# A change to a kernel

A Trainium2 kernel in Tile. Each change is traced through the code before it is run; then its result is given, and at the end why.

## The inputs

From the reference program:

~~~python
D_MODEL = 1024
BATCH = 1
SEQ = 512
DEPTH = 1
PLE_DIM = 256
NORM_EPS = 1e-6
DA_HEADS = 4
DA_HEAD_DIM = 64
DA_V_DIM = 2 * DA_HEAD_DIM
DA_QK = DA_HEADS * 2 * DA_HEAD_DIM
DA_WIDTH = DA_HEADS * DA_V_DIM
DA_IN_WIDTH = 2 * DA_QK + DA_WIDTH
ROPE_THETA = 500000.0
ROT_DIM = DA_HEAD_DIM // 4
Q_BLOCK = 128
RW_HEAD = 64
RW_WIDTH = D_MODEL - DA_WIDTH
RW_HEADS = RW_WIDTH // RW_HEAD
DECAY_LORA = 64
AAA_LORA = 64
GATE_LORA = 128
RW_IN_WIDTH = 3 * RW_WIDTH + DECAY_LORA + AAA_LORA + GATE_LORA
RW_GN_EPS = 64e-5
IN_WIDTH = DA_IN_WIDTH + RW_IN_WIDTH
PEER_HEADS = 8
N_KEYS = 128
N_EXPERTS = N_KEYS * N_KEYS
PEER_TOPK = 16
PEER_QDIM = 256
PEER_HALF = PEER_QDIM // 2
TOKEN_BLOCK = 128
kernel_name = "hymba_diffattn_rwkv7_peer_block"
~~~

The reference program's inputs, by name, type and shape:

~~~text
x: float32 [1, 512, 1024]
p: float32 [1, 1, 512, 256]
positions: int32 [1, 512]
norm_mix_g: float32 [1, 1024]
w_in: float32 [1, 1024, 3328]
lam_q1: float32 [1, 64]
lam_k1: float32 [1, 64]
lam_q2: float32 [1, 64]
lam_k2: float32 [1, 64]
da_subln_g: float32 [1, 128]
rw_mu: float32 [1, 1792]
rw_w0: float32 [1, 512]
rw_w_up: float32 [1, 64, 512]
rw_a0: float32 [1, 512]
rw_a_up: float32 [1, 64, 512]
rw_g_up: float32 [1, 128, 512]
rw_k_k: float32 [1, 512]
rw_k_a: float32 [1, 512]
rw_r_k: float32 [1, 8, 64]
rw_ln_g: float32 [1, 512]
rw_ln_b: float32 [1, 512]
w_out: float32 [1, 1024, 1024]
norm_ffn_g: float32 [1, 1024]
peer_w_q: float32 [1, 1024, 2048]
peer_sub_keys: float32 [1, 8, 2, 128, 128]
peer_u: float32 [1, 16384, 1024]
peer_v: float32 [1, 16384, 1024]
norm_ple_g: float32 [1, 1024]
ple_gate_w: float32 [1, 1024, 1024]
ple_proj_w: float32 [1, 256, 1024]
norm_final_g: float32 [1024]
~~~

## The kernel

This version passes the check below. Parts that the changes do not touch are left out, as marked.

~~~python
import math
from contextlib import ExitStack
import numpy as np
import concourse.bass as bass
import concourse.tile as tile
from concourse import mybir
F32 = mybir.dt.float32
F32R = mybir.dt.float32r
F16 = mybir.dt.float16
I32 = mybir.dt.int32
U32 = mybir.dt.uint32
AF = mybir.ActivationFunctionType
OP = mybir.AluOpType
AX = mybir.AxisListType
PSUM = bass.MemoryType.PSUM
T = 512
D = 1024
NB = 4
KC = 8
RW0 = 1536
LORA0 = 3072
NEG = -3.0e38
MASK = -2.0 ** 127
EPS = 1e-6
LAM_INIT = 0.8 - 0.6 * math.exp(-0.3 * 0)
# ... lines 26 to 32 stand in the diff
STEPS = 4
DA0 = (1, (0,))
PLE0 = (0, 1, 2, 3, 4, 5, 6, 7)
PLE1 = (1, (0,))
# ... lines 37 to 42 stand in the diff
        self.dbg = dbg or {}
        self.flip = 0
    def debug(self, name, src, dst=None):
        if name in self.dbg:
            self.nc.sync.dma_start(self.a[name] if dst is None else dst, src)
    def setup(self, base, wp):
        nc = self.nc
        self.wp = wp
        self.ident = base.tile([128, 128], F32, name="ident")
        nc.gpsimd.memset(self.ident, 1.0)
        nc.gpsimd.affine_select(self.ident, self.ident, pattern=[[1, 128]], base=0, channel_multiplier=-1,
# ... lines 54 to 56 left out
    def pool(self, ctx, name, bufs=1, **kw):
        if kw.get("space") != bass.MemoryType.DRAM:
            kw["reuse_waits"] = "tile"
        return ctx.enter_context(self.tc.tile_pool(name=name, bufs=bufs, **kw))
# ... lines 61 to 78 left out
    def rstd(self, pool, ss, n, eps, cols=1, name="rs"):
# ... lines 80 to 87 left out
    def rms(self, r, ss):
        nc = self.nc
        nc.scalar.activation(r, ss, AF.Sqrt, bias=self.eps, scale=1.0 / D)
        nc.vector.reciprocal(r, r)
    def split_later(self, hi, lo, src, eng=None, g=None):
        nc = self.nc
        eng = eng or nc.vector
        if g is not None and eng is nc.gpsimd:
            eng.tensor_scalar(src, src, g, None, op0=OP.mult)
            g = None
        self.last_hi = nc.scalar.activation(hi, src, AF.Copy, **({} if g is None else {"scale": g}))
        def rest():
            if g is None:
                self.last_lo = eng.tensor_tensor(lo, src, hi.bitcast(F32), op=OP.subtract)
            else:
                self.last_lo = eng.scalar_tensor_tensor(lo, src, g, hi.bitcast(F32), op0=OP.mult, op1=OP.subtract)
# ... lines 104 to 106 left out
    def transpose_split(self, psum, xn, hi, lo, t0=0, k_to=0, tag="tp"):
        nc = self.nc
        nk = xn.shape[1] // 128
        for k0 in range(0, nk, 4):
            kn = min(4, nk - k0)
            ps = psum.tile([128, 4, 128], F32, name="tps", tag=tag)
            for k in range(kn):
                nc.tensor.transpose(ps[:, k, :], xn[:, (k0 + k) * 128:(k0 + k + 1) * 128], self.ident)
            d = slice(k_to + k0, k_to + k0 + kn)
            self.split(hi[:, d, t0:t0 + 128], lo[:, d, t0:t0 + 128], ps[:, :kn, :])
    def fetch(self, src, pattern=None):
        raw = self.wp.tile([128, D], F32, name="wraw", tag="raw", bufs=3)
        n = 1
        for x in src.shape[1:]:
            n *= x
        self.nc.sync.dma_start(raw[:, :n] if len(src.shape) == 2 else
                               raw[:, :n].rearrange("p (k n) -> p k n", k=src.shape[1]), src)
        return raw[:, :n]
    def halves_of(self, n):
        whi = self.wp.tile([128, D], F32R, name="whi", tag="hi", bufs=2)
        wlo = self.wp.tile([128, D], F32R, name="wlo", tag="lo", bufs=2)
        return whi[:, :n], wlo[:, :n]
    def halves(self, raw, eng=None):
        whi, wlo = self.halves_of(raw.shape[1])
        self.split(whi, wlo, raw, eng)
        return whi, wlo
    def stream(self, w, c0, n, nk=KC, eng=None, g=None):
        for k in range(0, nk, 2):
# ... lines 135 to 137 left out
            else:
                hi, lo = self.halves_of(raw.shape[1])
            for j in range(2):
                s = slice(j * n, (j + 1) * n)
# ... lines 142 to 147 left out
    def proj_steps(self, psum, hi, lo, w, c0, n, consume, nk=KC, eng=None, g=None, among={}):
        nc = self.nc
        accs = [psum.tile([128, 512], F32, name=f"acc{b}", tag="acc", bufs=4) for b in range(NB)]
        for k, whi, wlo in self.stream(w, c0, n, nk, eng, g):
            for step in among.get(k, ()):
                step()
            for b in range(NB):
                s = slice(b * 128, b * 128 + 128)
# ... lines 156 to 158 left out
                nc.tensor.matmul(o, lo[:, k, s], whi, start=False, stop=(k == nk - 1))
            if k < nk - 1:
# ... lines 161 to 164 left out
    def resident(self, pool, w, ks, eng=None, g=None):
        out = []
        for k in ks:
            raw = self.fetch(w[k * 128:(k + 1) * 128, :])
            if k < 2:
                hi, lo = self.halves_of(raw.shape[1])
# ... lines 171 to 176 left out
    def proj_block(self, psum, hi, lo, w, consume, bufs=4):
        for e in range(2):
            self.proj_parts(psum, [(hi, lo, e)], w, [lambda ps: consume(e, ps)], bufs)
    def proj_parts(self, psum, parts, w, consumers, bufs=4):
        nc = self.nc
        outs = [psum.tile([128, 512], F32, name="accr", tag="acc", bufs=bufs) for _ in parts]
        for k, (whi, wlo) in enumerate(w):
            for o, (hi, lo, e) in zip(outs, parts):
                d = slice(512 * e, 512 * e + 512)
                hk, lk = (x[k // 4][:, k % 4] if isinstance(x, list) else x[:, k] for x in (hi, lo))
# ... lines 187 to 191 left out
    def mixer_consts(self, pool):
# ... lines 193 to 217 left out
        full = self.p2("mask", [128, 2, 128])
        nc.gpsimd.memset(full, 1.0)
        same_chunk(full[:, 0, :], 1)
        same_chunk(full[:, 1, :], 0)
        self.mask2 = pool.tile([128, 2, 32], F32, name="mask2")
        for c in range(4):
            q = slice(32 * c, 32 * c + 32)
            nc.gpsimd.tensor_copy(self.mask2[q], full[q, :, q])
        self.chunk_ind = pool.tile([128, 4], F32, name="chunk_ind")
        nc.gpsimd.memset(self.chunk_ind, -EXPH)
        nc.gpsimd.affine_select(self.chunk_ind, self.chunk_ind, pattern=[[-32, 4]], base=0, channel_multiplier=1,
# ... lines 229 to 242 stand in the diff
        self.a_up = pool.tile([65, 512], F32, name="a_up")
        nc.sync.dma_start(self.a_up[0:64, :], a["rw_a_up"])
        nc.sync.dma_start(self.a_up[64:65, :], a["rw_a0"])
        self.k_k = self.load_bcast(pool, "rw_k_k", 512)
        self.k_a = self.load_bcast(pool, "rw_k_a", 512)
        self.r_k = self.load_bcast(pool, "rw_r_k", 512)
    def late_consts(self, pool):
        nc, a = self.nc, self.a
        self.g_up = pool.tile([128, 512], F32, name="g_up")
        nc.sync.dma_start(self.g_up, a["rw_g_up"])
        self.ln_g = self.load_bcast(pool, "rw_ln_g", 512)
# ... lines 254 to 270 left out
    def rope_tables(self, pool, tmp):
# ... lines 272 to 282 left out
        nc.vector.tensor_tensor(ang, pf[:, :, None].to_broadcast([128, NB, 8]),
                                freq[:, None, :].to_broadcast([128, NB, 8]), op=OP.mult)
# ... lines 285 to 325 left out
            nc.vector.tensor_add(x0, x0, y)
        reduce(x0, "xr")
        self.sin = pool.tile([128, NB, 8], F32, name="sin")
        self.cos = pool.tile([128, NB, 8], F32, name="cos")
        lim = 3.1415925
        nc.vector.tensor_scalar(x0, x0, lim, -lim, op0=OP.min, op1=OP.max)
        self.behind(nc.scalar.activation(self.sin.rearrange("p b j -> p (b j)"), x0, AF.Sin), self.last_z)
        w = f("xw")
        nc.vector.tensor_scalar(x0, x0, math.pi / 2, None, op0=OP.add)
        nc.vector.tensor_scalar(w, x0, math.pi, -2 * math.pi, op0=OP.is_gt, op1=OP.mult)
        nc.vector.tensor_add(x0, x0, w)
# ... lines 337 to 345 stand in the diff
        zt = {}
        mu = self.p2("mu")
        nc.sync.dma_start(mu[:, :n], bcast_row(self.a["rw_mu"][:, g0:g0 + n], n))
        def consume(b, ps):
            zt[b] = self.p2("z")
            self.last_z = nc.scalar.activation(zt[b][:, :n], ps, AF.Copy, scale=rs[:, b:b + 1])
            if b == NB - 1:
                for x in range(NB):
                    shift(x)
        def shift(b):
            z, zp = zt[b], self.p2("zp")
# ... lines 357 to 368 left out
    def rw_keys(self, ks):
        nc, sm, p2 = self.nc, self.small, self.p2
        nr = sm.tile([128, NB * 8], F32, name="knr", bufs=1)
        kks = []
        for b in range(NB):
            kk = p2("kk")
            self.behind(nc.vector.tensor_mul(kk, ks[b], self.k_k), self.last_lo)
            sq = p2("ksq")
            self.behind(nc.scalar.activation(sq, kk, AF.Square), self.last_hi)
            nc.vector.tensor_reduce(nr[:, b * 8:b * 8 + 8], sq.rearrange("p (h i) -> p h i", h=8), axis=AX.X, op=OP.add)
            kks.append(kk)
        nr = self.rsqrt(sm, nr, NB * 8, "knx")
        nc.vector.tensor_scalar(nr, nr, 1e12, None, op0=OP.min)
        for b, kk in enumerate(kks):
            kk3 = kk.rearrange("p (h i) -> p h i", h=8)
            nc.vector.tensor_tensor(kk3, kk3, nr[:, b * 8:b * 8 + 8, None].to_broadcast([128, 8, 64]), op=OP.mult)
        return kks
    def rw_prepare(self, b, psum, r, k, v, kk, lx, st):
# ... lines 387 to 392 stand in the diff
        nc.tensor.transpose(pt[0:64, 0, :], lx[:, 0:64], ident)
        nc.tensor.transpose(pt[0:64, 1, :], lx[:, 64:128], ident)
        nc.tensor.transpose(pt[:, 2, :], lx[:, 128:256], ident)
        lw = sm.tile([65, 2, 128], F32, name="lw")
        nc.vector.memset(lw[64:65, :, :], 1.0)
        nc.vector.tensor_copy(lw[0:64, :, :], pt[0:64, 0:2, :])
        st["lg"] = sm.tile([128, 128], F32, name="lg", bufs=NB)
        self.anchor = nc.vector.tensor_copy(st["lg"], pt[:, 2, :])
        p1 = psum.tile([128, 512], F32, name="plw", tag="mm")
        nc.tensor.matmul(p1, lw[:, 0, :], self.w_up, start=True, stop=True)
        sw = p2("sw")
# ... lines 404 to 406 left out
        aa = p2("aa")
# ... lines 408 to 410 left out
        e_in, e_inv, e_ex, e_end = p2("e_in"), p2("e_inv"), p2("e_ex"), p2("e_end")
        nc.scalar.activation(e_in, pc, AF.Exp)
        nc.scalar.activation(e_inv, pc, AF.Exp, scale=-1.0)
# ... lines 414 to 422 left out
        st["pc"] = sm.tile([128, 4, 4], F32, name="pcc", bufs=NB)
        nc.scalar.activation(st["pc"], pp, AF.Exp)
        yield
        ka = p2("ka")
# ... lines 427 to 431 left out
        nc.sync.dma_start(self.d_xg[b][:, 0:512], al)
        nc.vector.tensor_mul(rt, r, e_in)
        self.anchor = nc.vector.tensor_mul(aa, aa, kk)
        yield
        be, kt = p2("be"), p2("kt")
        nc.vector.tensor_mul(be, aa, e_inv)
        nc.vector.tensor_mul(kt, k2, e_inv)
        bon = e_inv
        nc.vector.tensor_mul(bon, r, k2)
        nc.vector.tensor_mul(bon, bon, self.r_k)
        st["bonus"] = sm.tile([128, 8], F32, name="bonus", bufs=NB)
# ... lines 443 to 450 stand in the diff
        bet, ktt = p2("beT"), p2("ktT")
        st["rtT"] = p2("rtT", [128, 4, 128])
        for src, dst in ((be, bet), (al, art[:, :, 0, :]), (rt, art[:, :, 1, :]), (kt, ktt)):
            pt = psum.tile([128, 4, 128], F32, name="ptr", tag="tp")
            for m in range(4):
                nc.tensor.transpose(pt[:, m, :], src[:, m * 128:(m + 1) * 128], ident)
            if dst is bet or dst is ktt:
                nc.scalar.activation(dst, pt.rearrange("p m t -> p (m t)"), AF.Copy)
            else:
                nc.scalar.activation(dst, pt, AF.Copy)
                if src is rt:
                    self.anchor = nc.vector.tensor_copy(st["rtT"], pt)
# ... lines 463 to 465 left out
        for c in range(4):
            ad = self.ad[b // 2]
            dst = bass.AP(tensor=ad.tensor, offset=ad.offset + (b % 2 * 32 + c * 8) * 1024,
                          ap=[[32, 32], [1024, 8], [1, 32]])
            nc.sync.dma_start(dst, st["ab"][32 * c:32 * c + 32, :, 0, :])
        ak = self.diagonal(psum, ktt, art, "ak")
        yield
        for x, dram in ((0, self.d_xg[b][:, 512:1024]), (1, self.d_yk[b])):
            pg = psum.tile([128, 8, 64], F32, name="pg", tag="mm")
            for h in range(8):
                for c in range(4):
                    q = slice(32 * c, 32 * c + 32)
                    nc.tensor.matmul(pg[q, h, :], ak[q, h, x, :], v[q, h * 64:h * 64 + 64], start=True, stop=True)
            g = p2("akv")
            nc.scalar.activation(g, pg.rearrange("p h v -> p (h v)"), AF.Copy)
            nc.sync.dma_start(dram, g)
# ... lines 482 to 484 left out
    def diagonal(self, psum, lhs, art, name):
        nc = self.nc
        ps = [psum.tile([128, 4, 2, 32], F32, name="psA", tag="mm") for s in range(2)]
        for m in range(4):
            for s, c in self.corners():
                q, d = slice(64 * s, 64 * s + 64), slice(32 * c, 32 * c + 32)
                nc.tensor.matmul(ps[s][d, m, :, :], lhs[q, m * 128 + 32 * c:m * 128 + 32 * c + 32], art[q, m, :, d],
                                 start=True, stop=True)
        a = self.p2(name, [128, 8, 2, 32])
        for s in range(2):
            self.anchor = nc.vector.tensor_tensor(
                a[:, s:8:2, :, :], ps[s], self.mask2[:, None, :, :].to_broadcast([128, 4, 2, 32]), op=OP.mult)
        return a
    def rw_solve(self, half):
        nc = self.nc
        u = self.p4("sol_u", [128, 32, 32])
        x, pr = (self.p2(y, [128, 16, 32]) for y in ("sol_x", "sol_p"))
        uf, xf = (y.rearrange("p s t -> p (s t)") for y in (u, x))
        nc.gpsimd.memset(x, 0.0)
        for par in range(2):
            q = slice(64 * par, 64 * par + 64)
            nc.sync.dma_start(uf[q], self.ad[half])
            nc.gpsimd.memset(xf[q, par:512:34], 1.0)
        nc.gpsimd.memset(uf[:, 0:1024:33], 1.0)
        for t in range(1, 32):
            n, m = (t + 1) // 2, t + 1
            (self.behind if half == 0 else (lambda i, j: i))(nc.vector.tensor_tensor(pr[:, :n, :m], x[:, :n, :m],
                                                u[:, None, :m, t].to_broadcast([128, n, m]), op=OP.mult), self.anchor)
            nc.vector.tensor_reduce(x[:, :n, t], pr[:, :n, :m], axis=AX.X, op=OP.add)
            yield
        td = self.td[half]
        for par in range(2):
            dst = bass.AP(tensor=td.tensor, offset=td.offset + 32 * par, ap=[[1024, 64], [64, 16], [1, 32]])
            nc.sync.dma_start(dst, x[64 * par:64 * par + 64])
    def rw_solved(self, b, st, post, psum):
        nc = self.nc
        tt = self.p2("tt", [128, 8, 32])
        td = self.td[b // 2]
        for c in range(4):
            src = bass.AP(tensor=td.tensor, offset=td.offset + (b % 2 * 32 + c * 8) * 1024,
                          ap=[[32, 32], [1024, 8], [1, 32]])
# ... lines 526 to 534 stand in the diff
            for h in range(4):
                d = slice((4 * q + h) * 64, (4 * q + h) * 64 + 64)
                for c in range(4):
                    o = slice(32 * c, 32 * c + 32)
# ... lines 539 to 544 stand in the diff
            pm = psum.tile([128, 4, 96], F32, name="pmt", tag="mm")
            for h in range(8):
                m, o = h // 2, slice(64 * (h % 2), 64 * (h % 2) + 64)
                nc.tensor.matmul(pm[o, m, 0:64], wu[q, 0, h, :], st["bh"][q, h * 64:h * 64 + 64],
                                 start=True, stop=True)
            for h in range(8):
                m, o = h // 2, slice(64 * (h % 2), 64 * (h % 2) + 64)
                nc.tensor.matmul(pm[o, m, 64:96], wu[q, 0, h, :], st["ab"][q, h, 1, :], start=True, stop=True)
            nc.scalar.activation(mt[:, c, :, :], pm[:, :, 0:64], AF.Copy)
            nc.vector.tensor_tensor(st["rtT"][:, :, q], pm[:, :, 64:96], st["rtT"][:, :, q], op=OP.add)
        st["mt"] = mt
        st["rp"] = st["rtT"]
    def rw_states(self, b, st, s_in, psum):
        nc = self.nc
        st["s"] = []
        s = s_in
        for c in range(4):
            st["s"].append(s)
            if b == NB - 1 and c == 3:
# ... lines 564 to 576 stand in the diff
            else:
                for h in range(8):
                    m, o = h // 2, 64 * (h % 2)
                    nc.tensor.matmul(ps[o:o + 64, m, :], st["mt"][o:o + 64, c, m, :], s[o:o + 64, m, :],
                                     start=False, stop=(m == 3), skip_group_check=True)
                nc.vector.tensor_tensor(new, s, st["pc"][:, :, c, None].to_broadcast([128, 4, 64]), op=OP.mult)
                nc.vector.tensor_tensor(new, ps, new, op=OP.add)
            s = new
            yield
        st["after"] = s
    def rw_out(self, b, st, psum, out):
# ... lines 588 to 591 left out
        g = self.p2("rwg")
        nc.scalar.activation(g, p3, AF.Copy)
        bv = self.p2("bv", [128, 8, 64])
        nc.gpsimd.tensor_tensor(bv, st["v"].rearrange("p (h v) -> p h v", h=8),
                                st["bonus"][:, :, None].to_broadcast([128, 8, 64]), op=OP.mult)
        bvf = bv.rearrange("p h v -> p (h v)")
        nc.gpsimd.tensor_tensor(bvf, bvf, self.ln_b, op=OP.add)
        y = self.p2("y", [128, 8, 64])
        yk = st["yk"].rearrange("p (h v) -> p h v", h=8)
        py = [psum.tile([128, 4, 64], F32, name="py", tag="mm") for par in range(2)]
        for m in range(4):
            for par, c in self.corners():
                q = slice(32 * c, 32 * c + 32)
                nc.tensor.matmul(py[par][q, m, :], st["ab"][q, 2 * m + par, 1, :], st["wu"][q, 1, 2 * m + par, :],
                                 start=(m == 0), stop=st["s"][c] is None and m == 3, skip_group_check=True)
        for m in range(4):
            for par, c in self.corners():
# ... lines 609 to 611 left out
                o, q = slice(64 * par, 64 * par + 64), slice(32 * c, 32 * c + 32)
                nc.tensor.matmul(py[par][q, m, :], st["rp"][o, m, q], s[o, m, :], start=False,
                                 stop=(m == 3), skip_group_check=True)
        for par in range(2):
            nc.vector.tensor_tensor(y[:, par:8:2, :], py[par], yk[:, par:8:2, :], op=OP.add)
        mean = sm.tile([128, 8], F32, name="mean")
        nc.vector.tensor_reduce(mean, y, axis=AX.X, op=OP.add)
        nc.vector.tensor_scalar(mean, mean, 1.0 / 64, None, op0=OP.mult)
        nc.vector.tensor_tensor(y, y, mean[:, :, None].to_broadcast([128, 8, 64]), op=OP.subtract)
        sq = self.p2("ysq", [128, 8, 64])
        nc.scalar.activation(sq, y, AF.Square)
        var = sm.tile([128, 8], F32, name="var")
        nc.vector.tensor_reduce(var, sq, axis=AX.X, op=OP.add)
        r = self.rstd(sm, var, 64, 64e-5, cols=8, name="grs")
        nc.vector.tensor_tensor(y, y, r[:, :, None].to_broadcast([128, 8, 64]), op=OP.mult)
        yf = y.rearrange("p h v -> p (h v)")
        nc.vector.tensor_mul(yf, yf, self.ln_g)
        nc.vector.tensor_add(yf, yf, bvf)
        nc.vector.tensor_mul(out, yf, g)
    def da_rope(self, z):
        nc = self.nc
        v = z.rearrange("p b (g d) -> p b g d", g=8)
        t1, t2 = v[:, :, :, 0:8], v[:, :, :, 8:16]
        cos, sin = (x[:, :, None, :].to_broadcast([128, NB, 8, 8]) for x in (self.cos, self.sin))
        m = self.p4("rope", [128, 4, NB, 8, 8])
        m = [m[:, i] for i in range(4)]
        nc.vector.tensor_tensor(m[0], t1, cos, op=OP.mult)
        nc.vector.tensor_tensor(m[1], t2, sin, op=OP.mult)
        nc.vector.tensor_tensor(m[2], t2, cos, op=OP.mult)
        nc.vector.tensor_tensor(m[3], t1, sin, op=OP.mult)
        nc.vector.tensor_tensor(t1, m[0], m[1], op=OP.subtract)
        nc.vector.tensor_tensor(t2, m[2], m[3], op=OP.add)
    def da_turn(self, b, z, zT, psum):
        nc = self.nc
        pt = psum.tile([128, 4, 128], F32, name="ptq", tag="tp")
        for h in range(4):
            nc.tensor.transpose(pt[:, h, :], z[:, b, h * 128:(h + 1) * 128], self.ident)
        hi, lo = zT
        if isinstance(hi, list):
            for i in range(2):
                d = slice(b * 128, b * 128 + 128)
                self.split(hi[i][:, :, d], lo[i][:, :, d], pt[:, 2 * i:2 * i + 2, :])
        else:
            self.split(hi, lo, pt, g=0.125)
    def da_block(self, b, qT, kT, vs, psum, out):
        nc = self.nc
        nk = (b + 1) * 128
        sm = self.small
        av = []
        st = sm.tile([128, 4, 4], F32, name="sm")
        for h in range(4):
            pq = self.p4("pexp", [128, 2, 512])
            p = [pq[:, 0], pq[:, 1]]
            ps = [psum.tile([128, 512], F32, name="psS", tag="acc", bufs=4) for c in range(2)]
            for i, j in ((0, 0), (0, 1), (1, 0)):
                for c in range(2):
# ... lines 668 to 676 stand in the diff
                nc.scalar.activation(p[c][:, :nk], ps[c][:, :nk], AF.Exp, bias=mx,
                                     accum_out=st[:, 2 + c, h:h + 1])
            f = sm.tile([128, 1], F32, name="smf")
            nc.vector.reciprocal(f, st[:, 3, h:h + 1])
            nc.vector.scalar_tensor_tensor(f, f, st[:, 2, h:h + 1], self.nlam, op0=OP.mult, op1=OP.mult)
            self.anchor = nc.vector.scalar_tensor_tensor(p[0][:, :nk], p[1][:, :nk], f, p[0][:, :nk], op0=OP.mult, op1=OP.add)
            pt = psum.tile([128, 4, 128], F32, name="pta", tag="tp")
            for kb in range(b + 1):
                nc.tensor.transpose(pt[:, kb, :], p[0][:, kb * 128:kb * 128 + 128], self.ident)
            if h % 2 == 0:
                ah2 = self.p4("ah", [128, 2, 4, 128])
            ah = ah2[:, h % 2]
            nc.scalar.activation(ah[:, :b + 1, :], pt[:, :b + 1, :], AF.Copy)
            av.append(ah)
            yield
        po = psum.tile([128, 4, 128], F32, name="po", tag="acc", bufs=4)
# ... lines 693 to 699 left out
        sq = self.p2("osq", [128, 4, 128])
# ... lines 701 to 709 left out
    def ple_proj(self, psum):
        a = self.a
        w = [self.halves(self.fetch(a["ple_proj_w"][k * 128:(k + 1) * 128, :]), self.nc.gpsimd) for k in range(2)]
        hi, lo = (self.p4(f"p{x}", [128, 2, T], F32R) for x in ("hi", "lo"))
        raw = self.fetch(a["pT"].rearrange("(k p) t -> p k t", k=2))
        self.split(*(x.rearrange("p k t -> p (k t)") for x in (hi, lo)), raw, self.nc.gpsimd)
        yield
        for b in range(NB):
            s = slice(b * 128, b * 128 + 128)
            for e in range(2):
                def eat(ps):
                    o = self.p2("pp")
                    self.nc.scalar.activation(o, ps, AF.Copy)
                    self.nc.sync.dma_start(self.pd[b][:, 512 * e:512 * e + 512], o)
                self.proj_parts(psum, [(hi[:, :, s], lo[:, :, s], e)], w, [eat])
                yield
    def mixers(self, ocat_pool, psum):
        tc, nc, a = self.tc, self.nc, self.a
        w = a["w_in"]
        with ExitStack() as ctx:
            dram = self.pool(ctx, "mx_dram", space=bass.MemoryType.DRAM)
# ... lines 731 to 738 stand in the diff
            act = self.pool(c1, "mx_act", side="right")
            hi = act.tile([128, KC, T], F32R, name="uhi")
            lo = act.tile([128, KC, T], F32R, name="ulo")
            g = cpool.tile([128, KC], F32, name="g_mix")
            nc.sync.dma_start(g, a["norm_mix_gT"])
            rs = cpool.tile([128, NB], F32, name="r_mix")
            self.pages = self.pool(ctx, "mx_pages")
            ssx = cpool.tile([128, NB], F32, name="ss_mix")
            def columns(k):
                xt = self.p4("xt", [128, 2, T])
                nc.sync.dma_start(xt, a["xT"][k * 128:(k + 2) * 128, :].rearrange("(k p) t -> p k t", k=2))
                self.split(hi[:, k:k + 2], lo[:, k:k + 2], xt)
            def square(b):
                x = self.p4("xb")
                nc.sync.dma_start(x, a["x"][b * 128:b * 128 + 128, :])
                self.squares(x, x, ssx[:, b:b + 1])
            def row_scales():
                self.rms(rs, ssx)
            p2, p4 = self.p2, self.p4
# ... lines 758 to 760 left out
                     6: [lambda b=b: square(b) for b in range(NB)] + [lambda: self.mixer_consts(cpool)],
                     7: [row_scales]}
            for tag, c0, n in (("k", 512, 512), ("l", 1536, 256), ("r", 0, 512), ("v", 1024, 512)):
                z, consume = self.shift_group(rs, (lambda: self.small.tile([128, 256], F32, name="zsl", bufs=NB))
                                              if tag == "l" else (lambda: p2("zs")), c0, n)
                self.proj(psum, hi, lo, w, RW0 + c0, n, consume, g=g, among={} if zs else begin)
                zs[tag] = z
                if tag == MARK:
                    self.mark = self.last_hi
                    kk = self.rw_keys(zs["k"])
            self.rope_tables(cpool, cpool)
            self.lambdas(cpool)
            zd, qT, kT, vs = {}, {}, [[p4(f"kT{x}{i}", [128, 2, T], F32R) for i in range(2)]
                                  for x in ("hi", "lo")], {}
            def eat_z(b, ps):
                if b == 0:
                    zd[0] = self.pages.tile([128, NB, 512], F32, name="zqk", tag="p8", bufs=1)
                nc.scalar.activation(zd[0][:, b], ps, AF.Copy, scale=rs[:, b:b + 1])
            def eat_v(b, ps):
                vs[b] = p2("dav")
                nc.scalar.activation(vs[b], ps, AF.Copy, scale=rs[:, b:b + 1])
            sts = [{} for b in range(NB)]
            solve = self.rw_solve(0)
            def projections():
                for i, eat in enumerate((eat_z, eat_z, eat_v)):
                    yield from self.proj_steps(psum, hi, lo, w, 512 * i, 512, eat, g=g)
                    if i < 2:
                        self.da_rope(zd[0])
                    for b in range(NB) if i < 2 else ():
                        if i == 0:
                            qT[b] = [p2(f"qT{x}", [128, 4, 128], F32R) for x in ("hi", "lo")]
                        self.da_turn(b, zd[0], kT if i else qT[b], psum)
                        if b % DAP == DAP - 1:
                            yield
            ahead = projections()
            for _ in range(WEAVE[0]):
                next(ahead, None)
            for b in range(NB):
                for i, _ in enumerate(self.rw_prepare(b, psum, zs["r"][b], zs["k"][b], zs["v"][b],
                                                      kk[b], zs["l"][b], sts[b])):
                    for _ in range(PACE[b]):
                        next(solve, None)
                    for _ in range(WEAVE[1 + b][i % len(WEAVE[1 + b])]):
                        next(ahead, None)
            for _ in ahead:
                pass
            c1.close()
            ocat = [ocat_pool.tile([128, D], F32, name=f"ocat{b}") for b in range(NB)]
            ocat_pool.first = [ocat_pool.tile([128, KC, 128], F32R, name=f"o{x}0") for x in ("hi", "lo")]
# ... lines 810 to 820 left out
            def da():
                for b in range(NB):
                    yield from self.da_block(b, qT[b], kT, vs, psum, ocat[b][:, 0:512])
# ... lines 824 to 843 left out
    def out_proj(self, ocat, first, h, ss, psum):
        nc, a = self.nc, self.a
        with ExitStack() as ctx:
# ... lines 847 to 851 left out
            for b in range(NB):
                T_of[b] = first if b == 0 else [act.tile([128, KC, 128], F32R, name=f"o{x}{b}") for x in ("hi", "lo")]
# ... lines 854 to 857 left out
                def eat(b, e, ps):
                    d = slice(512 * e, 512 * e + 512)
                    nc.vector.tensor_tensor(h[b][:, d], ps, h[b][:, d], op=OP.add)
                    scr = act.tile([128, 512], F32, name="sqo", bufs=2)
# ... lines 862 to 867 left out
    def top16(self, tmp, src, n, vals, idx):
        nc = self.nc
        nc.vector.max(vals[:, 0:8], src)
        nc.vector.max_index(idx[:, 0:8], vals[:, 0:8], src)
        rest = tmp.tile([128, n], F32, name=f"rest{n}", bufs=2)
        nc.vector.match_replace(rest, vals[:, 0:8], src, NEG)
        nc.vector.max(vals[:, 8:16], rest)
        nc.vector.max_index(idx[:, 8:16], vals[:, 8:16], rest)
    def retrieve(self, hi, lo, pool):
# ... lines 877 to 884 left out
        with ExitStack() as ctx:
# ... lines 886 to 888 left out
            keys = qp.tile([128, 16, 128], F32, name="keys", bufs=1)
            nc.sync.dma_start(keys, a["sub_keys"])
            num = qp.tile([128, n], F16, name="num", bufs=1)
            nc.gpsimd.iota(num, pattern=[[1, n]], base=0, channel_multiplier=0,
                           allow_small_or_imprecise_dtypes=True)
            with ExitStack() as c2:
                psum = self.pool(c2, "q_psum", 4, space=PSUM)
                for cg in range(4):
                    accs = [psum.tile([128, 512], F32, name=f"accq{j}", tag="acc") for j in range(4)]
                    for k, whi, wlo in self.stream(a["peer_w_q"], cg * 512, 512, eng=nc.gpsimd if cg else nc.vector):
                        for j in range(4):
                            q = slice(j * 128, j * 128 + 128)
# ... lines 901 to 903 left out
                    qT = qp.tile([128, 4, T], F32, name="qTp")
                    for j in range(4):
                        nc.scalar.activation(qT[:, j, :], accs[j], AF.Copy)
                    for b in range(NB):
                        ps = sc.tile([128, 4, 128], F32, name="psc")
                        for j in range(4):
                            nc.tensor.matmul(ps[:, j, :], qT[:, j, b * 128:b * 128 + 128], keys[:, 4 * cg + j, :],
# ... lines 911 to 913 left out
            for b in (1, 2, 3, 0):
# ... lines 915 to 917 left out
                nc.vector.tensor_tensor(g, g, mx[:, :, None].to_broadcast([128, 8, 16]), op=OP.subtract)
# ... lines 919 to 922 left out
                nc.vector.tensor_tensor(g, g, sm[:, :, None].to_broadcast([128, 8, 16]), op=OP.mult)
        return ids, best
    def pick(self, b, cg, ps, tmp, num, n, runs, ids, best):
# ... lines 926 to 935 left out
        nc.scalar.activation(row, sf[:, :, 0, :], AF.Copy, scale=float(NKEY))
        cand = tmp.tile([128, 2, n], F32, name="cand")
        cid = tmp.tile([128, 2, n], F32, name="cid")
        for i, ni, nj, at in runs:
            shape = [128, 2, ni, nj]
            nc.vector.tensor_tensor(cand[:, :, at:at + ni * nj].rearrange("p h (i j) -> p h i j", j=nj),
                                    sv[:, :, 0, i:i + ni, None].to_broadcast(shape),
                                    sv[:, :, 1, None, 0:nj].to_broadcast(shape), op=OP.add)
# ... lines 944 to 955 left out
        nc.vector.tensor_copy(p16, pos[:, :, :, None].to_broadcast([128, 2, 16, 2]))
        oh = tmp.tile([128, 2, 16, n], F16, name="oh1")
        for j in range(2):
            nc.vector.tensor_tensor(oh[:, j].rearrange("p k (c d) -> p k c d", d=2),
                                    num.rearrange("p (c d) -> p c d", d=2)[:, None].to_broadcast([128, 16, n // 2, 2]),
                                    p16[:, j, :, None, :].to_broadcast([128, 16, n // 2, 2]), op=OP.is_equal)
        for j in range(2):
            sel = tmp.tile([128, 16, n], F32, name="sel")
            nc.gpsimd.tensor_tensor(sel, oh[:, j], cid[:, j, None, :].to_broadcast([128, 16, n]), op=OP.mult)
# ... lines 965 to 969 left out
    def peer(self, outer, acc0, hdram, rp, hi, lo, xn0, u2, close):
# ... lines 971 to 980 left out
        with ExitStack() as ctx:
            dram = self.pool(ctx, "pe_dram", space=bass.MemoryType.DRAM)
# ... lines 983 to 985 left out
            ahead = [dram.tile([128, NT], F32, name=f"ahead{n}") for n in range(AHEAD)]
            def fetch(tick):
                kind, c = tick
                src = a["ple_gate_w"][c * 128:(c + 1) * 128, :] if kind == "T" else a["peer_uT"][c].rearrange("p k j -> p (k j)") if kind == "H" else \
                    a["peer_v"][c * 128:c * 128 + 128, :]
                weights[tick] = self.fetch(src)
            def halves(tick, eng=nc.vector):
                kind, c = tick
                raw = weights[tick]
                weights[tick] = self.halves_of(raw.shape[1])
# ... lines 996 to 998 left out
            def hidden(c, psum, among=()):
                whi, wlo = weights.pop(("H", c))
                ps = psum.tile([128, NT], F32, name="phid", tag="hid")
                for k in range(KC):
                    s = slice(k * 128, k * 128 + 128)
# ... lines 1004 to 1008 left out
                if c < AHEAD:
                    g = rp.tile([128, D], F32, name="row", bufs=ROWS)[:, :NT]
                else:
                    g = cp.tile([128, NT], F32, name="gelu", bufs=3)
# ... lines 1013 to 1017 left out
            def recall(c):
                if c < AHEAD:
                    cs[c] = cp.tile([128, NT], F32, name="gelu", bufs=3)
# ... lines 1021 to 1057 left out
            for b in range(1, NB):
                s = slice((b - 1) * 128, b * 128)
                pt = ps_a.tile([128, 2, 128], F32, name="ptg", tag="g")
                for i, src in enumerate((ids[b], gate[b])):
                    nc.tensor.transpose(pt[:, i, :], src.rearrange(flat), self.ident)
                it = rp.tile([128, D], F32, name="row", bufs=ROWS)[:, :NT].bitcast(I32)
                it = it.rearrange("p (x t) -> p x t", x=3)
                nc.vector.tensor_copy(it[:, 0], pt[:, 0, :])
                nc.vector.tensor_scalar(it[:, 1], it[:, 0], 7, None, op0=OP.logical_shift_right)
                nc.vector.tensor_scalar(it[:, 2], it[:, 0], 127, None, op0=OP.bitwise_and)
                nc.vector.tensor_copy(ij[:, :, s, :], it[:, 1:3, :, None].to_broadcast([128, 2, 128, 2]))
                g2 = pt[:, 1, :, None].to_broadcast([128, 128, 2])
# ... lines 1070 to 1073 left out
            def gate_hot(grp, q):
# ... lines 1075 to 1077 left out
                s = slice(q * TB, q * TB + TB)
                def spread(v, n):
                    return v[:, s, None, :].to_broadcast([128, TB, n // 2, 2])
                def pairs(x):
                    return x.rearrange("p t (n d) -> p t n d", d=2)
                def count(c0, n):
                    return iot[:, c0:c0 + n].rearrange("p (n d) -> p n d", d=2)[:, None].to_broadcast([128, TB, n // 2, 2])
# ... lines 1085 to 1090 left out
            def gate_dense(grp, at, jj, gi, psum):
# ... lines 1092 to 1096 left out
                nc.scalar.activation(o, ps.rearrange("p t i -> p i t"), AF.Copy)
# ... lines 1098 to 1111 left out
            def combine(c, psum, among=()):
                vhi, vlo = weights.pop(("V", c))
                chi, clo = cs.pop(c)
                for b in range(NB - 1):
                    s = slice(b * 128, b * 128 + 128)
# ... lines 1117 to 1134 left out
            def issue(upto):
                while state["issued"] < min(upto, len(queue)):
# ... lines 1137 to 1140 left out
                    row = rp.tile([128, D], F32, name="row", bufs=ROWS)
                    nc.gpsimd.indirect_dma_start(out=row, out_offset=None, in_=a["peer_u" if kind == "U" else "peer_v"],
                                                 in_offset=bass.IndirectOffsetOnAxis(ap=idx[:, k:k + 1], axis=0))
                    rows[kind, k] = row
            def use():
# ... lines 1146 to 1157 left out
                else:
                    s = slice(k * 16, k * 16 + 16)
# ... lines 1160 to 1170 left out
            with tc.manual_schedule():
# ... lines 1172 to 1181 left out
                for i in range(AHEAD, len(ticks)):
                    kind, n = ticks[i]
                    fetch((ticks + [("T", k) for k in range(3)])[i + 3])
                    if i + 3 >= len(ticks):
                        r = rp.tile([128, D], F32, name="row", bufs=ROWS)
# ... lines 1187 to 1218 left out
        return ph, [acc0] + res, outs, [list(x) for x in zip(*first_T)], g_ple, [weights["T", k] for k in range(3)]
    def tail(self, psum, h, outs, first, g, begun):
        tc, nc, a = self.tc, self.nc, self.a
        with ExitStack() as ctx:
# ... lines 1223 to 1236 left out
            rs = act.tile([128, NB], F32, name="r_ple")
            hs = [first] + [[act.tile([128, KC, 128], F32R, name=f"t{x}{b}") for x in ("hi", "lo")]
                            for b in range(1, NB)]
# ... lines 1240 to 1243 left out
                w[k] = [act.tile([128, D], F32R, name=f"g{x}{k}") for x in ("hi", "lo")]
                self.split(*w[k], raws[k], eng, g=g[:, k:k + 1])
            def add(b):
                for e in range(2):
                    d = slice(512 * e, 512 * e + 512)
                    nc.vector.tensor_tensor(h[b][:, d], outs[b - 1, e], h[b][:, d], op=OP.add)
            def squares(b):
                ssb = tmp.tile([128, 1], F32, name="ss")
                nc.scalar.activation(tmp.tile([128, D], F32, name="sqs", bufs=1), h[b], AF.Square, accum_out=ssb)
                self.rms(rs[:, b:b + 1], ssb)
            def part(b, c0, n, ks, order):
                for k in ks:
                    if k == order[0]:
                        accs[b, c0] = psum.tile([128, 512], F32, name="accr", tag=next(banks))[:, :n]
                    o, d = accs[b, c0], slice(c0, c0 + n)
                    hk, lk = (x[k // 4][:, k % 4] if isinstance(x, list) else x[:, k] for x in hs[b])
# ... lines 1260 to 1262 left out
            def eat(b, c0, n, i):
                d = slice(c0, c0 + n)
                sg = tmp.tile([128, 512], F32, name="psg")[:, :n]
                last = nc.scalar.activation(sg, accs.pop((b, c0)), AF.Sigmoid, scale=rs[:, b:b + 1])
                if (b, c0 + n) == (NB - 1, D):
                    self.behind(nc.scalar.activation(tmp.tile([128, 1], F32, name="early"), self.eps, AF.Sqrt), last)
# ... lines 1269 to 1271 left out
            def finish(b, n):
# ... lines 1273 to 1278 left out
                for e in range(2):
                    d = slice(512 * e, 512 * e + 512)
# ... lines 1281 to 1317 left out
    def build(self):
        nc, a = self.nc, self.a
        with ExitStack() as ctx:
            base = self.pool(ctx, "base")
            self.setup(base, self.pool(ctx, "weights"))
            dram = self.pool(ctx, "dram", space=bass.MemoryType.DRAM)
            self.pd = [dram.tile([128, D], F32, name=f"pd{b}") for b in range(NB)]
# ... lines 1325 to 1327 left out
                def tile(s, *args, **kw):
                    s.pool = s.pool or self.pool(octx, "ocat", side="right")
                    return s.pool.tile(*args, **kw)
# ... lines 1331 to 1342 left out
            g = self.load_bcast(inp, "norm_ffn_g", D, bufs=1)
# ... lines 1344 to 1346 left out
            hd = [dram.tile([128, D], F32, name=f"hd{b}") for b in range(1, NB)]
            with ExitStack() as c2:
# ... lines 1349 to 1356 left out
                with ExitStack() as c3:
                    psum = self.pool(c3, "n2_ps", 2, space=PSUM)
                    for b in range(NB):
# ... lines 1360 to 1363 left out
                        for d in (slice(0, 512), slice(512, D)):
# ... lines 1365 to 1371 left out
                for src, dst in ((hi, dhi), (lo, dlo)):
                    nc.sync.dma_start(dst.bitcast(F32), src[:, :, 128:].bitcast(F32))
# ... lines 1374 to 1407 left out
def kernel(**inputs):
# ... lines 1409 to 1413 left out
    for n, v in laid.items():
        arrays[f"in_{n}_dram"] = v
        aps[n] = nc.dram_tensor(f"in_{n}_dram", v.shape, mybir.dt.from_np(v.dtype), kind="ExternalInput").ap()
# ... lines 1417 to 1421 left out
~~~

## The check

Each version is built for the chip and then run in the instruction-level simulator with its race detector on. The run must end, and the outputs must be finite and agree with the reference within bounds. A version can fail by a data race, a semaphore race, a deadlock, NaN or inf, wrong values, a read of memory that it has not written, or a refusal by the build. The simulator fills memory that was never written with NaN and refuses most reads of bytes that still belong to an earlier tile. Tile gives a tile its slot at its first write; tiles of one tag take their slots in the order in which the code first writes them, while other ready work may be reordered; a deadlock over slots is found when the kernel is built.

## Change 1, to the kernel above

~~~diff
--- before.py
+++ after.py
@@ -26,7 +26,7 @@
 EXPH = math.exp(-0.5)
 NKEY = 128
 WEAVE = (0, (1, 1, 1, 1, 1, 1, 0, 0), (1, 1, 1, 1, 1, 1, 0, 0), (1, 1, 1, 1, 1, 1, 0, 0), (1, 1, 1, 1, 1, 1, 0, 0))
-PACE = (0, 0, 4, 0)
+PACE = (0, 0, 2, 2)
 SUMJ = 3
 MARK = "r"
 DAP = 4
@@ -37,6 +37,8 @@
 DA1 = (3, (0, 1))
 def bcast_row(ap, n):
     return bass.AP(tensor=ap.tensor, offset=ap.offset, ap=[[0, 128], [1, n]])
+def by_row(ap):
+    return bass.AP(tensor=ap.tensor, offset=ap.offset, ap=[[512, 4], [2048, 32], [1, 512]])
 class Kernel:
     def __init__(self, tc, a, dbg=None):
         self.tc, self.nc, self.a = tc, tc.nc, a
@@ -229,14 +231,17 @@
                                 compare_op=OP.is_ge, fill=0.0)
         nc.gpsimd.affine_select(self.chunk_ind, self.chunk_ind, pattern=[[32, 4]], base=31, channel_multiplier=-1,
                                 compare_op=OP.is_ge, fill=0.0)
-        causal = pool.tile([128, 128], F32, name="causal")
+        causal = self.p2("causal", [128, 128])
         nc.gpsimd.memset(causal, 0.0)
         nc.gpsimd.affine_select(causal, causal, pattern=[[-1, 128]], base=0, channel_multiplier=1,
                                 compare_op=OP.is_ge, fill=MASK)
-        self.causal = pool.tile([128, 128], F32R, name="causal_r")
-        nc.gpsimd.tensor_copy(self.causal, causal)
-        self.ident_r = pool.tile([128, 128], F32R, name="ident_r")
-        nc.gpsimd.tensor_copy(self.ident_r, self.ident)
+        self.causal, self.ident_r = (pool.tile([128, 2, 128], F32R, name=x) for x in ("causal_r", "ident_r"))
+        for dst, src in ((self.causal, causal), (self.ident_r, self.ident)):
+            both = self.p2("both", [128, 2, 128])
+            for i in range(4):
+                q, r = slice(64 * (i // 2), 64 * (i // 2) + 64), slice(64 * (i % 2), 64 * (i % 2) + 64)
+                nc.sync.dma_start(both[q, i % 2, :], src[r, :])
+            nc.gpsimd.tensor_copy(dst, both)
         self.w_up = pool.tile([65, 512], F32, name="w_up")
         nc.sync.dma_start(self.w_up[0:64, :], a["rw_w_up"])
         nc.sync.dma_start(self.w_up[64:65, :], a["rw_w0"])
@@ -337,9 +342,9 @@
         nc.vector.tensor_scalar(x0, x0, lim, -lim, op0=OP.min, op1=OP.max)
         nc.scalar.activation(self.cos.rearrange("p b j -> p (b j)"), x0, AF.Sin)
     def p2(self, name, shape=(128, 512), dt=F32):
-        return self.pages.tile(list(shape), dt, name=name, tag="p2", bufs=30)
+        return self.pages.tile(list(shape), dt, name=name, tag="p2", bufs=28)
     def p4(self, name, shape=(128, 1024), dt=F32):
-        return self.pages.tile(list(shape), dt, name=name, tag="p4", bufs=11)
+        return self.pages.tile(list(shape), dt, name=name, tag="p4", bufs=12)
     def shift_group(self, rs, alloc, g0, n):
         nc = self.nc
         zs = {}
@@ -387,6 +392,7 @@
         nc = self.nc
         ident, sm, p2, p4 = self.ident, self.small, self.p2, self.p4
         st["v"] = v
+        nc.sync.dma_start(by_row(self.d_v[b]), v)
         self.behind(nc.scalar.activation(lx[:, 0:64], lx[:, 0:64], AF.Tanh), self.mark)
         self.behind(nc.scalar.activation(lx[:, 128:256], lx[:, 128:256], AF.Sigmoid), self.mark)
         pt = psum.tile([128, 3, 128], F32, name="ptl", tag="tp")
@@ -443,8 +449,8 @@
         bh, kh = aa, k2
         nc.vector.tensor_mul(bh, aa, e_end)
         self.anchor = nc.vector.tensor_mul(kh, k2, e_end)
-        nc.sync.dma_start(self.d_bh[b], bh)
-        nc.sync.dma_start(self.d_kh[b], kh)
+        nc.sync.dma_start(by_row(self.d_bh[b]), bh)
+        nc.sync.dma_start(by_row(self.d_kh[b]), kh)
         yield
         nc.vector.tensor_reduce(st["bonus"], bon.rearrange("p (h i) -> p h i", h=8), axis=AX.X, op=OP.add)
         art = p4("art", [128, 4, 2, 128])
@@ -526,9 +532,16 @@
             nc.sync.dma_start(tt[32 * c:32 * c + 32], src)
         xg = self.p4("xg", [128, 2, 512])
         nc.sync.dma_start(xg.rearrange("p x c -> p (x c)"), self.d_xg[b])
-        for x, dram in (("bh", self.d_bh), ("kh", self.d_kh), ("yk", self.d_yk)):
-            st[x] = self.p2(x + "r")
-            nc.sync.dma_start(st[x], dram[b])
+        st["bh"], st["yk"] = self.p2("bhr"), self.p2("ykr")
+        nc.sync.dma_start(st["bh"], by_row(self.d_bh[b]))
+        st["bk"], st["uv"] = self.p4("bk", [128, 4, 4, 64]), self.p4("uv", [128, 4, 4, 64])
+        for par in range(2):
+            o = 64 * par
+            for dst, x in ((st["bk"][o:o + 32], self.d_bh[b]), (st["bk"][o + 32:o + 64], self.d_kh[b]),
+                           (st["uv"][o + 32:o + 64], self.d_v[b])):
+                nc.sync.dma_start(dst.rearrange("p c m i -> p (c m) i"), bass.AP(tensor=x.tensor, offset=x.offset + o,
+                                                                                 ap=[[2048, 32], [128, 16], [1, 64]]))
+        nc.sync.dma_start(st["yk"], self.d_yk[b])
         wu = post.tile([128, 2, 8, 64], F32, name="wu", bufs=2)
         for q in range(2):
             ps = psum.tile([128, 4, 2, 64], F32, name="pwu", tag="mm")
@@ -539,6 +552,9 @@
                     nc.tensor.matmul(ps[o, h, :, :], tt[o, 4 * q + h, :], xg[o, :, d], start=True, stop=True)
             nc.scalar.activation(wu[:, :, 4 * q:4 * q + 4, :], ps.rearrange("p h x v -> p x h v"), AF.Copy)
         st["wu"] = wu
+        for c in range(4):
+            for par in range(2):
+                nc.sync.dma_start(st["uv"][64 * par:64 * par + 32, c], wu[32 * c:32 * c + 32, 1, par::2, :])
         mt = self.p4("mt", [128, 4, 4, 64])
         for c in range(4):
             q = slice(32 * c, 32 * c + 32)
@@ -564,13 +580,10 @@
                 break
             ps = psum.tile([128, 4, 64], F32, name="pst", tag="tp")
             last = s is None
-            q = slice(32 * c, 32 * c + 32)
-            for i in range(2):
-                for h in range(8):
-                    m, o, d = h // 2, 64 * (h % 2), slice(64 * h, 64 * h + 64)
-                    x, y = (st["kh"][q, d], st["v"][q, d]) if i else (st["bh"][q, d], st["wu"][q, 1, h, :])
-                    nc.tensor.matmul(ps[o:o + 64, m, :], x, y, start=(i == 0 and m == 0),
-                                     stop=last and i == 1 and m == 3, skip_group_check=True)
+            for h in range(8):
+                m, o = h // 2, 64 * (h % 2)
+                nc.tensor.matmul(ps[o:o + 64, m, :], st["bk"][o:o + 64, c, m, :], st["uv"][o:o + 64, c, m, :],
+                                 start=(m == 0), stop=last and m == 3, skip_group_check=True)
             new = self.p2("state", [128, 4, 64])
             if s is None:
                 nc.vector.tensor_copy(new, ps)
@@ -668,9 +681,11 @@
                     o = slice(64 * c, 64 * c + 64)
                     nc.tensor.matmul(ps[c][:, :nk], qT[i][o, h, :], kT[j][h // 2][o, h % 2, :nk],
                                      start=i + j == 0, stop=i == 1)
-            for c in range(2):
-                nc.tensor.matmul(ps[c][:, b * 128:nk], self.ident_r, self.causal, start=False, stop=True,
-                                 skip_group_check=True)
+            for i in range(2):
+                for c in range(2):
+                    o = slice(64 * c, 64 * c + 64)
+                    nc.tensor.matmul(ps[c][:, b * 128:nk], self.ident_r[o, i, :], self.causal[o, i, :], start=False,
+                                     stop=i == 1, skip_group_check=True)
             for c in range(2):
                 mx = st[:, c, h:h + 1]
                 nc.vector.tensor_reduce(mx, ps[c][:, :nk], axis=AX.X, op=OP.max, negate=True)
@@ -731,8 +746,8 @@
             self.ad = [dram.tile([64, 1024], F32, name=f"ad{i}") for i in range(2)]
             self.td = [dram.tile([64, 1024], F32, name=f"td{i}") for i in range(2)]
             self.d_xg = [dram.tile([128, 1024], F32, name=f"d_xg{b}") for b in range(NB)]
-            self.d_bh, self.d_kh, self.d_yk = ([dram.tile([128, 512], F32, name=f"d_{x}{b}") for b in range(NB)]
-                                               for x in ("bh", "kh", "yk"))
+            self.d_bh, self.d_kh, self.d_v, self.d_yk = ([dram.tile([128, 512], F32, name=f"d_{x}{b}") for b in range(NB)]
+                                               for x in ("bh", "kh", "v", "yk"))
             cpool = self.pool(ctx, "mx_const")
             self.small = self.pool(ctx, "mx_small", 2)
             c1 = ExitStack()
~~~

### Trace

1. The diff, hunk by hunk.
- `PACE` goes from (0,0,4,0) to (0,0,2,2), so the half-0 solve is spread over blocks 2 and 3.
- `by_row` is a DRAM view `[[512,4],[2048,32],[1,512]]`.
- `causal` moves to a p2 page. `causal_r` and `ident_r` become [128,2,128], filled through `both` (p2) by DMAs.
- p2 bufs go from 30 to 28, p4 bufs from 11 to 12.
- `rw_prepare` stores `v` to `d_v`. `bh` and `kh` are stored through `by_row`.
- `rw_solved` drops the `kh` load and adds `bk` and `uv` (p4) with their DMAs, plus 8 DMAs from `wu`.
- `rw_states` uses 8 matmuls of K=64 in place of 16 of K=32.
- `da_block` splits the mask matmul into two K=64 parts.
- The `d_v` DRAM tiles are added.

2. Does `by_row` cover the tile exactly? Partition p = 32c+t goes to offset 512c + 2048t. For p=0 the offset is 0. For p=33 (c=1, t=1) it is 2560. For p=127 it is 1536+63488 = 65024, ending at 65536 = 128*512. Rows do not overlap, and each element is named once. Storing `bh` and loading `st["bh"]` use the same view, so the round trip is the identity.

3. The view has shape [4,32,512] while the SBUF side is [128,512]. Counts match at 65536 and the flattened order is the same. The printed lines do not show whether the builder wants equal shapes. The SBUF operand itself is written with partitions in dim 0, so it does not take the form the Trainium skill warns of in its DMA page, where a later dim of an SBUF pattern steps partitions. What remains is a risk of refusal, not a shown fault.

4. `bk` loads: the source is `offset=x.offset + o`, `ap=[[2048,32],[128,16],[1,64]]`. Index j = 4c+m gives 128j = 512c+128m, and adding 64*par selects head 2m+par of chunk c. The destination `rearrange("p c m i -> p (c m) i")` has shape [32,16,64], which is equal. Last element: 31*2048 + 15*128 + 64 + 63 = 65535, in bounds.

5. Is every row of `bk` and `uv` written? For par=0, `bk` rows 0-31 come from `d_bh` and 32-63 from `d_kh`; for par=1, rows 64-95 and 96-127. `uv` rows 32-63 and 96-127 come from `d_v`. Rows 0-31 and 64-95 come from `wu[32 * c:32 * c + 32, 1, par::2, :]`, shape [32,4,64], into `uv[..., c]`, shape [32,4,64], for all four c. All 128 rows are written before `rw_states`. The `wu` DMAs stand after both q copies, so all 8 heads exist. `par::2` gives heads par, par+2, par+4, par+6, the m order.

6. The state product: K rows o..o+31 contract bh with wu, rows o+32..o+63 contract kh with v. That is the removed sum over `i in range(2)`, with the same heads and the same output `ps[o:o + 64, m, :]`. Operands are both at partitions o, F32, output 64x64.

7. Accumulation bits: h=0 starts quadrants 0 and 1 of the bank, h=1 (m=0) starts quadrants 2 and 3. Then h=2..7 have start False at other columns, overwriting where bits are clear. The `mt` matmuls add afterwards. The Trainium skill's PSUM page limits the `first_mm` clear to the written quadrants, so h=1 does not disturb h=0's partial. Row tiles 0-63 and 64-127 write one bank; do they collide? Their outputs lie in partitions 0-63 and 64-127, so never one bank and quadrant; the measured collision is within one quadrant. Only in the same parity do writes share a quadrant, and those share the row tile, too.

8. Mask: `both[q, i % 2, :]` from `src[r, :]`: i=0 puts rows 0-63 at partitions 0-63, slot 0; i=1 rows 64-127 at 0-63, slot 1; i=2 and i=3 repeat these at partitions 64-127. Summing `ident_r[o, i].T @ causal[o, i]` over i yields the full 128x128 mask for either c. Width is nk-128b = 128. c=0 and c=1 write separate `psS` tiles. MASK is a power of two, so the F32R copy keeps it; zero times it is a signed zero, and no NaN arises. `both` is 256 floats in a 512-float slot, fully written.

9. Do the pages exist in time? `mixer_consts` runs inside the k=6 `among` step, after `self.pages = ...`. `self.ident` was built in `setup`. `causal` is read only by the DMAs into `both`, tracked by Tile.

10. DRAM: `d_v[b]` is written in `rw_prepare` for each b, before `rw_solved` reads it. `v` is not modified afterwards. `d_kh` keeps its writer and gains the strided reader. Hand-built patterns over DRAM tiles keep the tensor and offset, as `self.td` accesses do, so each load is tied to its store.

11. Space: p2 loses 2*2048 B, p4 gains 4096 B, net zero. The constants lose 512 B and gain 2*512 B: +512 B per partition. The total cannot be formed from the printed lines; growth is small.

12. Slots of p4: kT holds 4. A block in `rw_solved` needs xg, bk, uv and mt, 4 more. `da_block` holds two `ah` and one or two `pexp`. These come to 12 for one block with two `pexp`, the figure of bufs=12, leaving out `sol_u` of a solve and the two p4 tiles of `ple_proj`. If the next block's `rw_solved` is ordered before the previous block's states, the sum is higher, but lines 810 to 820, which order them, are left out.

13. Slots of p2: after preparation v, rtT and ab hold 12, qT 8, dav 4: 24. `rw_solved` adds tt, bhr and ykr: 27 of 28 without the pages of a solve; earlier it was 28 of 30 on the same count. During block 3, `sol_x` and `sol_p` now stay live longer, beside temporaries such as ak and akv. If dav is written while they are live, 24+2 leaves 2. That is tight. The yields that place these writes are partly left out, so neither a cycle nor its absence is shown.

14. Pace: if block 2 and block 3 each yield about 8 times, 2*8+2*8 equals the former 4*8, enough for the 31 solve steps. `self.anchor` always names an instruction already traced, so the order edges point backwards.

15. Weighing: layout, arithmetic, bits, partitions and coverage all close. The remaining risks are a slot deadlock at build from p2=28 or p4=12, then a refusal over the `by_row` shapes or 512 B. The riskiest new access is the matmul over `st["uv"]`, closed by the eight `wu` DMAs together with the `d_v` load. The forecast is a pass, with deadlock the nearest alternative.

Verdict before the run: it passes the check (chance of passing: 70 in 100).

### Result

The version deadlocked.

~~~text
DeadlockException: Deadlock detected!
Tile sol_p_1794 (needed by I-1801, InstTensorTensor from kernel.py::517) is waiting for a slot of tag 'p2' of pool 'mx_pages' (bufs=28); all of that tag's slots are held by aa_1769, ab_1230, ab_1603, e_end_1776, e_ex_1775, e_in_1773, e_inv_1774, kk_745, kk_750, qThi_1481, qThi_1490, qThi_1499, qThi_1508, qTlo_1482, qTlo_1491, qTlo_1500, qTlo_1509, rtT_1156, rtT_1521, sol_x_1793, zs_376, zs_384, zs_724, zs_732, zs_923, zs_931, zs_939, zs_947.
Tile whi_4638 (needed by I-4640, InstActivation from kernel.py::100) is waiting for a slot of tag 'hi' of pool 'weights' (bufs=2); all of that tag's slots are held by whi_2592, whi_2598.
Tile wraw_4682 (needed by I-4683, InstDMACopy from kernel.py::124) is waiting for a slot of tag 'raw' of pool 'weights' (bufs=3); all of that tag's slots are held by wraw_2604, wraw_4636, wraw_4642.
If the tiles on a line above must be live at the same time, raise bufs= for their tag or give some of them another tag.
  line 1433, in kernel: with tile.TileContext(nc) as tc:
~~~

## Trying a fix

The first line is the fault; the `whi` and `wraw` waits likely follow. Step 13 looked at block 3, but this is block 2. The 28 holders are four `v` pages, two each of `k`, `r` and `kk` for blocks 2 and 3, eight `qT`, two `ab`, two `rtT`, `aa`, four `e_` pages and `sol_x`. `sol_p` is page 29, and `ka`, written next, is likely page 30, while the `e_` pages still have readers. `bufs=28` set it off; the parent had 30. A repair can supply two pages. Keeping twelve p4 slots as well would cost 4096 B. The single `p8` page is idle after the key `da_turn`, and holds exactly `bk` plus `uv`, so p4 can return to 11.

~~~diff
--- before.py
+++ after.py
@@ -343,7 +343,7 @@
         nc.scalar.activation(self.cos.rearrange("p b j -> p (b j)"), x0, AF.Sin)
     def p2(self, name, shape=(128, 512), dt=F32):
-        return self.pages.tile(list(shape), dt, name=name, tag="p2", bufs=28)
+        return self.pages.tile(list(shape), dt, name=name, tag="p2", bufs=30)
     def p4(self, name, shape=(128, 1024), dt=F32):
-        return self.pages.tile(list(shape), dt, name=name, tag="p4", bufs=12)
+        return self.pages.tile(list(shape), dt, name=name, tag="p4", bufs=11)
     def shift_group(self, rs, alloc, g0, n):
         nc = self.nc
@@ -535,5 +535,6 @@
         st["bh"], st["yk"] = self.p2("bhr"), self.p2("ykr")
         nc.sync.dma_start(st["bh"], by_row(self.d_bh[b]))
-        st["bk"], st["uv"] = self.p4("bk", [128, 4, 4, 64]), self.p4("uv", [128, 4, 4, 64])
+        bkuv = self.pages.tile([128, 2, 4, 4, 64], F32, name="bkuv", tag="p8", bufs=1)
+        st["bk"], st["uv"] = bkuv[:, 0], bkuv[:, 1]
         for par in range(2):
             o = 64 * par
~~~

Block 2 again has the parent's 30 p2 pages, and block 3 needs no more even with the solve running there. Page space equals that of the failing version, and p4 keeps its parent demand. The new risk is the single `p8` slot: if the left-out lines 810 to 820 call `rw_solved` for the next block before `rw_states` of this one, `bkuv` waits for those states, and it deadlocks if they in turn wait on work behind it. The 512 B of constants also remain. A pass is the likelier outcome. Chance of passing: 72 in 100.

The patched version passed the check.

The run confirms that 30 `p2` pages build with the solve spread over blocks 2 and 3, and that one `bkuv` slot suffices; it was not run on a chip. It does not show that `ka` needs page 30, since 29 was not tried. The patch cures the fault. It takes back both slot counts, 28 for `p2` and 12 for `p4`, moves `bk` and `uv` to the `p8` slot, and keeps the rest of the change. With one slot, the next block's `bk` and `uv` loads wait for this block's state matmuls. The pass does not tell how the left-out lines 810 to 820 order `rw_solved` and `rw_states`.

## Why change 1 failed

The cause is `bufs=28` for tag `p2`. `rw_solve(0)` begins at the yield of block 2 after `st["pc"]`, with `sol_x` on the last page.

The rule that decides is the check's own: tiles of one tag are first written in code order. The pages of block 2 that could free a slot are freed by products traced after that yield, and `ka = p2("ka")` is first written there, so behind `sol_p`. `sol_x` is freed only after the solve, which needs `sol_p`. The wait is a cycle.

Before the change, `bufs=30` protected these lines: the old `PACE` began the solve at the same yield and met the same 29 live pages, with one to spare.

On a chip. The build stops while the instructions are being ordered, so no program exists and nothing reaches a chip.

The trace in hindsight. Step 13 failed. It counted 24 after all preparation and then placed the danger "During block 3". It never counted at the solve's first write, which the printed `PACE = (0, 0, 2, 2)` puts in block 2. There 22 earlier pages are live: four of `v`, two each of `k`, `r` and `kk` for blocks 2 and 3, eight `qT`, two `ab` and two `rtT`. With `e_in, e_inv, e_ex, e_end = p2(...)`, `aa = p2("aa")` and `x, pr` this gives 22 + 5 + 2 = 29 against 28. `dav`, which it brought in, is not yet live there. Its close, "neither a cycle nor its absence is shown", gave up too early: some yields are left out, but the printed `PACE` and the `yield` after `st["pc"]` already pointed to the place to count.

Step 14 checked that the pace gives enough solve steps and that the order edges point backwards, but not which pages are live when the first solve step comes.

Step 15 named the right risk first but forecast a pass. Its second worry, a refusal over the `by_row` shapes or the 512 B, did not come true: the patched version keeps both and passed. Whether 12 slots of `p4` would have held `bk` and `uv` as well was not run, since the patched version moves them to `p8`.

To carry over. When a change lowers `bufs` of a shared tag under interleaved generators, count the live tiles at the first write of each tile of that tag, including inputs kept for later blocks and the current block's temporaries. Where the count exceeds `bufs`, ask whether any holder can be freed without the waiting tile or a later tile of that tag. If none can, the build deadlocks.
